# A change to a kernel

A Trainium2 kernel in raw Bass. Each change is traced through the code before it is run; then its result is given, and at the end why.

## The inputs

From the reference program:

~~~python
D_MODEL = 2048
BATCH = 1
SEQ = 256
DEPTH = 1
N_MIXERS = 4
Q_BLOCK = 128
EPS = 1e-6
FOX_HEADS = 16
FOX_HEAD_DIM = D_MODEL // FOX_HEADS
LRU_WIDTH = 2688
LRU_BLOCKS = 16
LRU_BLOCK_DIM = LRU_WIDTH // LRU_BLOCKS
CONV_WIDTH = 4
LRU_C = 8.0
SB_HEADS = 16
SB_HEAD_DIM = D_MODEL // SB_HEADS
MLSTM_HEADS = 4
MLSTM_QK_DIM = D_MODEL // 2 // MLSTM_HEADS
MLSTM_V_DIM = D_MODEL // MLSTM_HEADS
MLSTM_CHUNK = 64
MLSTM_M_INIT = -1e30
D_FF = 4 * D_MODEL
N_ATT_HEADS = 8
HEAD_DIM = 128
ATT_WIDTH = N_ATT_HEADS * HEAD_DIM
MOBA_BLOCK = 256
MOBA_TOPK = 3
Q_CHUNK = 128
N_SGU_GROUPS = 8
SGU_GROUP_DIM = 128
SGU_WIDTH = N_SGU_GROUPS * SGU_GROUP_DIM
SGU_CHUNK = 128
IN_SPLITS = (ATT_WIDTH, ATT_WIDTH, ATT_WIDTH, ATT_WIDTH,
             SGU_WIDTH, SGU_WIDTH, SGU_WIDTH,
             D_MODEL, D_MODEL)
IN_WIDTH = 4 * ATT_WIDTH + 3 * SGU_WIDTH + 2 * D_MODEL
NEG_INF = -1e30
_drawn_inputs = setup_inputs
def setup_inputs(seed=0):
    out = dict(first_inputs(seed))
    for name, value in second_inputs(seed + 1).items():
        if name != "x":
            out[name + "_2"] = value
    return out
def setup_inputs(seed=0):
    import zlib
    import numpy as np
    out = dict(_drawn_inputs(seed))
    spreads = {}
    factors = {'norm_g_2': 8.0,
     'q_norm_g_2': 25.024,
     'k_norm_g_2': 26.042,
     'sgu_norm_g_2': 27.012,
     'b_spatial_2': 4.703}
    for name, (base, spread) in spreads.items():
        noise = np.random.default_rng([zlib.crc32(name.encode()), seed]).standard_normal(out[name].shape)
        drawn = base * np.exp(spread * noise) if base else spread * noise
        out[name] = __import__('jax').numpy.asarray(drawn.astype(out[name].dtype))
    for name, factor in factors.items():
        out[name] = (out[name] * factor).astype(out[name].dtype)
    return out
~~~

## The kernel

This version passes the check below. Parts that the changes do not touch are left out, as marked.

~~~python
import collections
from contextlib import ExitStack
import concourse.bass as bass
from concourse import mybir
ALU = mybir.AluOpType
ACT = mybir.ActivationFunctionType
AX = mybir.AxisListType
F32 = mybir.dt.float32
F32R = mybir.dt.float32r
P = 128
TOK = 256
NT = TOK // P
D = 2048
KT = D // P
# ... lines 15 to 18 left out
RING = 4
TILE_CHUNKS = 2
GROUP_CHUNKS = 8
GROUP_COLS = 512
WIDE_CHUNKS = 16
# ... lines 24 to 32 left out
OUT_WIDE = 2
# ... lines 34 to 51 left out
GROUPS_BEFORE = {"fox_v": 0, "fox_out": 4, "mlp_head": 8, "mlp": 10, "qkv": 19, "gates": 24, "proj_b": 32,
                 "proj_a": 36, "out": 40}
RES_ADDS = [(0, 0, 256), (0, 256, 512), (0, 512, 1024), (1, 0, 512), (1, 512, 1024), (0, 1024, 1536),
# ... lines 55 to 65 left out
def build(nc, stream, x, x_turned, fox_w_f, fox_b_f, norm_rows, norm_cols, w_spatial, b_spatial, head_cols, out):
    fox_scratch = nc.dram_tensor("cum_rows", (FOX_HEADS, TOK), F32, kind="Internal").ap()
    with ExitStack() as ctx:
        def sb(name, shape, dt=F32):
            return ctx.enter_context(nc.sbuf_tensor(name, shape, dt))
        def sem(name):
            return ctx.enter_context(nc.semaphore(name))
# ... lines 73 to 101 left out
        cols = sb("cols", [P, 3, KT])
# ... lines 103 to 119 left out
        group_sum = wide[:, 0:NT * D].rearrange("p (t n) -> p t n", t=NT)
# ... lines 121 to 153 left out
        h_part = [gate_flat[:, 2048 + n * 512:2560 + n * 512] for n in range(4)]
# ... lines 155 to 175 left out
        bank = [ctx.enter_context(nc.psum_tensor(f"bank{n}", [P, 512], F32)) for n in range(8)]
# ... lines 177 to 182 left out
        out_bank = [bank[2:6], [bank[0], bank[6], bank[7], bank[1]]]
# ... lines 184 to 203 left out
        chunk_done = sem("chunk_done")
        half_group_done = sem("half_group_done")
# ... lines 206 to 284 left out
        join_step = sem("join_step")
# ... lines 286 to 301 left out
        vb_sums = sem("vb_sums")
# ... lines 303 to 331 left out
        out_ready = sem("out_ready")
        stored = sem("stored")
        block = ctx.enter_context(nc.Block())
        @block.sync
        def _(sp):
            def load(c, slot):
                sp.dma_start(raw[:, slot, :],
# ... lines 339 to 341 left out
            def load_res(n):
                block_cols = slice(n * GROUP_COLS, (n + 1) * GROUP_COLS)
                sp.dma_start(res[:, :, block_cols], x_rows[:, :, block_cols]).then_inc(res_in[n], 16)
            def load_turned(n):
                k0, k1 = TURNED_BLOCKS[n]
                here = slice(4096 + k0 * TOK if n else 4080, 4096 + k1 * TOK)
                there = slice(16 + k0 * TOK if n else 0, 16 + k1 * TOK)
                sp.dma_start(gate_flat[:, here], x_turned[:, there]).then_inc(x_feat_in[n], 16)
            def load_half(c, half):
                half_cols = slice(half * GROUP_COLS, (half + 1) * GROUP_COLS)
                sp.dma_start(raw[:, c, half_cols], stream[c, :, half_cols]).then_inc(first_landed[2 * c + half], 16)
# ... lines 353 to 361 left out
            load(3, 3)
            load_turned(5)
            for j in range(1, 4):
                for slot in range(RING):
                    sp.wait_ge(lo_ready, j * RING + (slot + 1 - RING))
                    load(j * RING + slot, slot)
                    if (j, slot) in ((1, 0), (1, 1)):
                        load_turned(6 + slot)
                    if (j * RING + slot) in (6, 8, 10, 12):
                        load_res((j * RING + slot - 6) // 2)
            with sp.Fori(4, N_CHUNKS // RING) as j:
                for slot in range(RING):
                    sp.wait_ge(lo_ready, j * RING + (slot + 1 - RING))
                    load(j * RING + slot, slot)
# ... lines 376 to 386 stand in the diff
                pe.wait_ge(tile_taken[b], taken + 1)
                for half in range(TILE_CHUNKS):
                    pe.wait_ge(hi_ready, c + (half + 1))
                    for k in range(8):
                        pe.matmul(tile_sum[b][:, :], w_hi[:, slot + half, k * P:(k + 1) * P],
                                  h_both[:, 8 * half + k, :], start=half == 0 and k == 0, stop=False)
                for half in range(TILE_CHUNKS):
                    pe.wait_ge(lo_ready, c + (half + 1))
                    for k in range(8):
                        mm = pe.matmul(tile_sum[b][:, 0:TOK], w_lo[:, slot + half, k * P:(k + 1) * P],
                                       h_both[:, 8 * half + k, 0:TOK], start=False, stop=half == 1 and k == 7)
                    mm.then_inc(chunk_done, 1)
            def group_chunk(c, slot, j, dst, x_hi, x_lo, chunks=GROUP_CHUNKS, k0=0):
                pe.wait_ge(lo_ready, c + 1)
                last = j == chunks - 1
                steps = [(k, t) for k in range(2) for t in range(NT)]
                if last:
                    steps = [(k, t) for t in range(NT) for k in range(2)]
                for k, t in steps:
                    w = slice(k * GROUP_COLS, (k + 1) * GROUP_COLS)
                    tt = slice(t * P, (t + 1) * P)
                    parts = ((x_hi, w_hi), (x_lo, w_hi), (x_hi, w_lo))
                    for n, (xt, wt) in enumerate(parts):
                        mm = pe.matmul(dst[t][:, :], xt[:, k0 + 2 * j + k, tt], wt[:, slot, w],
                                       start=j == 0 and k == 0 and n == 0, stop=last and k == 1 and n == 2)
                    if last and k == 1 and t == 0:
                        mm.then_inc(half_group_done, 1)
                mm.then_inc(chunk_done, 1)
            def half_chunk(c, slot, j, dst, x_hi, x_lo, t, between={}):
                pe.wait_ge(lo_ready, c + 1)
                tt = slice(t * P, (t + 1) * P)
                for k in range(2):
                    if k in between:
                        between[k]()
                    w = slice(k * GROUP_COLS, (k + 1) * GROUP_COLS)
                    parts = ((x_hi, w_hi), (x_lo, w_hi), (x_hi, w_lo))
                    for n, (xt, wt) in enumerate(parts):
                        mm = pe.matmul(dst[t][:, :], xt[:, 2 * j + k, tt], wt[:, slot, w],
                                       start=j == 0 and k == 0 and n == 0,
                                       stop=j == GROUP_CHUNKS - 1 and k == 1 and n == 2)
                if t == 1:
                    mm.then_inc(chunk_done, 1)
                elif j == GROUP_CHUNKS - 1:
                    mm.then_inc(half_group_done, 1)
# ... lines 431 to 444 left out
            def opening_chunk(j):
                def products(k, xt, wt, first=False):
                    w = slice(k * GROUP_COLS, (k + 1) * GROUP_COLS)
                    for t in range(NT):
                        mm = pe.matmul(group_bank[0][t][:, :], xt[:, 2 * j + k, t * P:(t + 1) * P], wt[:, j % RING, w],
                                       start=first, stop=False)
                    return mm
                if j < HALVED_CHUNKS:
                    for k in range(2):
# ... lines 454 to 465 left out
                        mm = products(k, h_hi, w_lo)
                else:
# ... lines 468 to 473 left out
                    for k in range(2):
                        mm = products(k, h_hi, w_lo)
                mm.then_inc(chunk_done, 1)
# ... lines 477 to 484 left out
            def turn_step(norm, s):
# ... lines 486 to 489 left out
                for k in range(2):
                    for n, t in enumerate(tokens):
                        f0 = j * 256 + k * P
                        mm = pe.transpose(turn_cols(norm, s, k)[:, n * P:(n + 1) * P], res[:, t, f0:f0 + P],
                                          ident[:, :])
                mm.then_inc(xt_done, 1)
# ... lines 496 to 509 left out
            def first_groups(c, taken, norm, before={}):
                def h_in(s):
                    pe.wait_ge(h_ready, step_count(norm, s) + 1)
                def half_by_parts(j, t):
                    def products(xt, wt, first=False):
                        for k in range(2):
                            mm = pe.matmul(group_bank[0][t][:, :], xt[:, 2 * j + k, t * P:(t + 1) * P],
                                           wt[:, j, k * GROUP_COLS:(k + 1) * GROUP_COLS],
                                           start=first and k == 0, stop=False)
                        return mm
# ... lines 520 to 522 left out
                    if t == 0 and j == 3:
# ... lines 524 to 526 left out
                        mm = products(h_hi, w_lo)
                    else:
# ... lines 529 to 531 left out
                        mm = products(h_lo, w_hi)
                    if t == 1:
                        mm.then_inc(chunk_done, 1)
# ... lines 535 to 551 left out
            def scores(n):
# ... lines 553 to 555 left out
                pe.matmul(score[:, P:384], q_head[:, P:TOK], k_head[:, :], start=True,
                          stop=True).then_inc(s_done, 1)
            def turn_probs(n):
                pe.wait_ge(prob_ready, 2 * n + 2)
                for b in range(3):
                    mm = pe.transpose(turned[:, b * P:(b + 1) * P], prob[:, b * P:(b + 1) * P], ident[:, :])
                mm.then_inc(t_done, 1)
            def weigh_values(n):
# ... lines 564 to 567 left out
                pe.matmul(pv_sum[:, 0:TOK], v_head[:, 0, :], probT[:, 0:TOK], start=True, stop=False)
                pe.matmul(pv_sum[:, P:TOK], v_head[:, 1, :], probT[:, TOK:384], start=False,
# ... lines 570 to 573 left out
            for k in range(KT):
                mm = pe.matmul(turned[:, :], f_cols[:, k, :], h_both[:, k, :], start=k == 0, stop=k == KT - 1)
            mm.then_inc(f_done, 1)
            def rows_of_rstd(norm):
                pe.wait_ge(diag_ready, norm)
                for t in range(NT):
                    mm = pe.matmul(score[:, t * P:(t + 1) * P], ones[:, :], rstd_diag[:, t, :],
                                   start=True, stop=True)
                mm.then_inc(rows_done, 1)
            def turn_gates():
                pe.wait_ge(f_rows_ready, 2)
                for t in range(NT):
                    mm = pe.matmul(turned[:, 256 + 16 * t:272 + 16 * t], f_rows[:, t * P:(t + 1) * P], f_fold,
                                   start=True, stop=True)
                mm.then_inc(f_turned, 1)
# ... lines 589 to 592 left out
            for b in range(NT):
                pe.matmul(turned[0:FOX_HEADS, 0:TOK], f_log[:, b, :], tri[:, b, :], start=b == 0, stop=b == 1)
            pe.matmul(turned[:, 256:272], tri[:, 0, 0:P], f_log[:, 0, :], start=True, stop=True)
            pe.matmul(turned[:, 272:288], tri[:, 0, P:TOK], f_log[:, 0, :], start=True, stop=False)
            pe.matmul(turned[:, 272:288], tri[:, 1, P:TOK], f_log[:, 1, :], start=False,
# ... lines 598 to 624 left out
            def turn_head(g):
# ... lines 626 to 628 left out
                for b in range(2):
                    for q in range(2):
                        for t in range(NT):
                            f0 = g * GROUP_COLS + (2 * b + q) * P
                            mm = pe.transpose(bank[6 + b][:, q * TOK + t * P:q * TOK + (t + 1) * P],
                                              head_h[:, t, f0:f0 + P], ident[:, :])
                    mm.then_inc(head_turned, 1)
# ... lines 636 to 644 left out
                else:
                    pe.wait_ge(ff_ready, g * 16 + kt - 7)
            def cols_of(n):
                return slice(n * GROUP_COLS, (n + 1) * GROUP_COLS)
            def product(dst, x_parts, w_parts, start=False, stop=False):
                pe.matmul(dst[:, :], x_parts[0], w_parts[0], start=start, stop=False)
                pe.matmul(dst[:, :], x_parts[1], w_parts[0], start=False, stop=False)
                return pe.matmul(dst[:, :], x_parts[0], w_parts[1], start=False, stop=stop)
            def w_block(slot, n):
                return [part[:, slot, cols_of(n)] for part in (w_hi, w_lo)]
            def wide_chunk(c, j, kt, plain, x, bank_free={}, final=False):
                first, last = j == 0, j == WIDE_CHUNKS - 1
                pe.wait_ge(lo_ready, c + j + 1)
                for t in range(NT):
                    for n in range(2):
                        if first and 2 * t + n in bank_free:
                            bank_free[2 * t + n]()
                        x_block = [part[:, kt, t * P:(t + 1) * P] for part in x]
                        mm = product(plain[2 * t + n], x_block, w_block(j % RING, n), first, last)
                        if last and final and (t, n) == (1, 0):
                            mm.then_inc(half_group_done, 1)
                    if last and t == 0:
                        mm.then_inc(half_group_done, 1)
                mm.then_inc(chunk_done, 1)
            def seven_products(c, j, q, w, plain, seven, x, forms, x_formed, pairs=SEVEN_PAIRS):
                kt = 2 * pairs[q]
                slot = j % RING
                first, last = q == 0, q == len(pairs) - 1
                def x_block(k, t):
                    return [part[:, kt + k, t * P:(t + 1) * P] for part in x]
                def x_form(f):
                    return [part[:, q, f, :] for part in (forms.x_hi, forms.x_lo)]
                def w_form(f):
                    return [part[:, f, :] for part in (forms.w_hi, forms.w_lo)]
                pe.wait_ge(lo_ready, c + j + 1)
                product(seven[0], x_block(0, 0), w_block(slot, 0), first, last)
                pe.wait_ge(x_form_ready, x_formed + q + 1)
                product(seven[1], x_form(0), w_block(slot, 1), first, last).then_inc(chunk_done, 1)
                pe.wait_ge(lo_ready, c + j + 2)
                product(plain[0], x_block(1, 0), w_block(slot + 1, 0))
                product(plain[1], x_form(3), w_block(slot + 1, 1)).then_inc(chunk_done, 1)
                pe.wait_ge(form_lo_ready, steps_before(w) + q + 1)
                product(seven[3], x_form(2), w_form(1), first, last)
                product(seven[2], x_form(1), w_form(0), first, last)
                product(plain[2], x_block(1, 1), w_form(2)).then_inc(forms_done, 1)
            def joined(w):
                pe.wait_ge(join_step, 8 * w + 2)
            def fifth_read(w):
                return lambda: pe.wait_ge(join_step, 8 * w + 4)
            def wide_group(g, n):
                c = FIRST["mlp"] + g * 64 + 32 + 16 * n
                w = 2 * g + n
                plain, seven = plain_bank[n], seven_bank[n]
# ... lines 698 to 701 left out
                for j in range(0, WIDE_CHUNKS, 2):
# ... lines 703 to 705 left out
                    if j in SEVEN_AT:
                        if w:
                            pe.wait_ge(join_step, 8 * w)
# ... lines 709 to 711 left out
                        seven_products(c, j, SEVEN_AT.index(j), w, plain, seven, (a_hi, a_lo), mlp_forms, STEPS * g)
                        continue
                    tiles_read = {2 + b: lambda b=b: pe.wait_ge(tile_taken[b], g * 8 + 21) for b in range(2)}
                    for k in range(2):
                        wide_chunk(c, j + k, 2 * pair + k, plain, (a_hi, a_lo),
                                   tiles_read if n == 0 else {3: fifth_read(w - 1)})
            def qkv_group(i):
                c = FIRST["qkv"] + 16 + 16 * i
                w = WIDE_GROUPS + i
                plain, seven = h_bank[i % 2], h_seven[i % 2]
# ... lines 722 to 725 left out
                for j in range(0, WIDE_CHUNKS, 2):
                    pair = PAIR_ORDER[j // 2]
                    if j in SEVEN_AT:
                        if i:
                            pe.wait_ge(join_step, 8 * w)
                        else:
                            pe.wait_ge(group_taken[1], 8)
                        seven_products(c, j, SEVEN_AT.index(j), w, plain, seven, (h_hi, h_lo), qkv_forms,
                                       STEPS * FF_GROUPS)
                        continue
                    for k in range(2):
                        wide_chunk(c, j + k, 2 * pair + k, plain, (h_hi, h_lo),
# ... lines 738 to 752 left out
            pe.wait_ge(join_step, 8 * WIDE_GROUPS)
# ... lines 754 to 762 left out
            with pe.Fori(0, 4) as i:
                for b in range(2):
                    pe.wait_ge(w_s_ready, 1)
                    pe.wait_ge(vb_head_ready, i * 2 + (b + 1))
                    for t in range(NT):
                        mm = pe.matmul(mix_bank[b][:, t * P:(t + 1) * P], vb_head[b][:, t, :], one(w_s, i * 2 + b),
                                       start=True, stop=True)
                    mm.then_inc(mix_done, 1)
# ... lines 771 to 776 left out
            def gate_head(h, b, taken, first):
# ... lines 778 to 780 left out
                for j in range(GROUP_CHUNKS):
                    group_chunk(c + j, j % RING, j, gate_bank[b], h_hi, h_lo)
                    if j == 1:
                        if not first:
                            weigh_values(n - 1)
                        pe.wait_ge(qk_norm_ready, h * 2 + 2)
                        for q in range(4):
                            mm = pe.transpose(turned[:, q * P:(q + 1) * P], qk_norm[:, q, :], ident[:, :])
                        mm.then_inc(qk_turned, 1)
# ... lines 790 to 792 left out
            pe.wait_ge(join_step, 8 * (WIDE_GROUPS + QKV_WIDE))
# ... lines 794 to 800 left out
            def turn_merged(n):
# ... lines 802 to 804 left out
                for b in range(2):
                    for q in range(2):
                        for t in range(NT):
                            f0 = (2 * b + q) * P
                            mm = pe.transpose(bank[6 + b][:, q * TOK + t * P:q * TOK + (t + 1) * P],
                                              merged[n % 2][:, t, f0:f0 + P], ident[:, :])
                    mm.then_inc(merged_turned, 1)
# ... lines 812 to 824 left out
            def out_group(i):
# ... lines 826 to 831 left out
                for j in range(0, WIDE_CHUNKS, 2):
# ... lines 833 to 835 left out
                    if j in OUT_AT[i]:
                        if i:
                            pe.wait_ge(out_ready, 4)
# ... lines 839 to 852 left out
        def _(act):
            def split(c, slot, lap):
                act.wait_ge(chunk_done, c + 1)
# ... lines 856 to 880 left out
            def fox_att_hi(n):
                act.wait_ge(pv_done, n + 1)
                nc.scalar.activation(one(a_hi, n), pv_sum[:, 0:TOK], ACT.Copy).then_inc(att_hi, 1)
# ... lines 884 to 886 left out
            act.dma_start(cols[:, :, :], norm_cols).then_inc(cols_in, 16)
# ... lines 888 to 901 left out
            def first_half(c, half):
                half_cols = slice(half * GROUP_COLS, (half + 1) * GROUP_COLS)
                act.wait_ge(first_landed[2 * c + half], 16)
# ... lines 905 to 966 left out
            def group_squares(c, g, n, sums, done):
                act.wait_ge(half_group_done, GROUPS_BEFORE["fox_out"] + n + 1)
                for t in range(NT):
                    if t == 1:
                        act.wait_ge(chunk_done, c + GROUP_CHUNKS)
# ... lines 972 to 1009 left out
            def fox_square(t):
                if t == 0:
                    act.wait_ge(half_group_done, GROUPS_BEFORE["fox_out"] + 4)
                else:
                    act.wait_ge(chunk_done, FIRST["fox_out"] + 32)
# ... lines 1015 to 1023 left out
            def keep_head(g):
# ... lines 1025 to 1029 left out
                for t in range(NT):
                    half = head_h[:, t, g * GROUP_COLS:(g + 1) * GROUP_COLS]
                    nc.scalar.activation(half, half, ACT.Square).then_inc(head_squared, 1)
# ... lines 1033 to 1079 left out
            def first_part(w, forms, seven):
# ... lines 1081 to 1083 left out
                if w == WIDE_GROUPS + QKV_WIDE + 1:
                    act.wait_ge(out_ready, 4)
                nc.scalar.activation(forms.part[0], seven[0][:, :], ACT.Copy).then_inc(form_hi_ready, 1)
            def wide_splits(g, n):
                c = FIRST["mlp"] + g * 64 + 32 + 16 * n
                w = 2 * g + n
                for j in range(WIDE_CHUNKS):
# ... lines 1091 to 1093 left out
            def scale_addends(w, t):
                for n in range(2):
                    block = 2 * t + n
                    act.wait_ge(join_step, 8 * w + block + 5)
                    nc.scalar.activation(addend[block], addend[block], ACT.Copy,
# ... lines 1099 to 1101 left out
            def ff_square(n, t):
# ... lines 1103 to 1109 left out
                nc.scalar.activation(junk, group_sum[:, t, n * GROUP_COLS:(n + 1) * GROUP_COLS],
# ... lines 1111 to 1157 left out
            def vb_in(n):
                act.wait_ge(rstd_ready, 3)
                for t in range(NT):
# ... lines 1161 to 1163 left out
                    if m >= 2:
                        act.wait_ge(vb_sums, m - 1)
# ... lines 1166 to 1192 left out
            def qkv_squares(i, block, half):
                t, n = divmod(block, 2)
                if half == 0:
                    act.wait_ge(join_step, 8 * (WIDE_GROUPS + i) + block + 5)
                    if 4 * i + block >= 2:
                        act.wait_ge(qkv_sq, 4 * i + block - 1)
                for head in range(2 * half, 2 * half + 2):
                    at = i * 8 + 4 * n + head
                    ins = nc.scalar.activation(gelu_a[:, n, head * P:(head + 1) * P],
                                               h_part[block][:, head * P:(head + 1) * P], ACT.Square,
                                               scale=rstd[:, t:t + 1], accum_out=head_sq[:, t, at:at + 1])
                if half == 1:
                    ins.then_inc(qkv_sq, 1)
            def qkv_scale(i, block):
                t, n = divmod(block, 2)
                act.wait_ge(join_step, 8 * (WIDE_GROUPS + i) + block + 5)
                start = i * 1024 + n * GROUP_COLS
                nc.scalar.activation(qkv[:, t, start:start + GROUP_COLS], h_part[block], ACT.Copy,
                                     scale=rstd[:, t:t + 1]).then_inc(qkv_in, 1)
            def qkv_part(i, at):
                block, piece = divmod(at, 3)
                if piece < 2:
                    qkv_squares(i, block, piece)
# ... lines 1216 to 1223 stand in the diff
                        for at in parts_after.get(j, ()):
                            qkv_part(i - 1, at)
            for block in range(4):
                qkv_scale(QKV_WIDE - 1, block)
            def uz_chunks(base, i, b):
                return (FIRST["sgu_uz"] + base * 16 + (i * 4 + 2 * b),
                        i + (FIRST["sgu_uz"] // RING + base * 4 + 1))
            act.wait_ge(forms_done, STEPS * (WIDE_GROUPS + QKV_WIDE))
            with act.Fori(0, 4) as i:
                for b in range(2):
                    g = i * 2 + b
                    c, lap = uz_chunks(0, i, b)
                    split(c, 2 * b, lap)
                    act.wait_ge(uz_scaled, g + 1)
# ... lines 1238 to 1262 left out
            def gate_head(h, b, first):
# ... lines 1264 to 1268 left out
                nc.scalar.activation(q_head[:, :], turned[:, 0:TOK], ACT.Copy,
                                     scale=hscale[:, 0:1]).then_inc(q_ready, 1)
                if not first:
# ... lines 1272 to 1290 left out
            def merged_to_hi(n):
                for b in range(2):
                    act.wait_ge(merged_turned, 2 * n + b + 1)
                    for q in range(2):
                        nc.scalar.activation(h_hi[:, 4 * n + 2 * b + q, :], bank[6 + b][:, q * TOK:(q + 1) * TOK],
# ... lines 1296 to 1315 left out
            for j in range(4, WIDE_CHUNKS):
                wide_split(c, w, j, out_forms, out_seven[0], OUT_AT[0])
            for j in range(WIDE_CHUNKS - RING):
                wide_split(c + 16, w + 1, j, out_forms, out_seven[1], OUT_AT[1])
        @block.vector
        def _(dve):
# ... lines 1322 to 1339 left out
            def soften(n, add):
                dve.wait_ge(s_done, n + 1)
                nc.vector.tensor_tensor(logit[:, :], score[:, 0:384], add[:, :], ALU.add).then_inc(logit_ready, 1)
# ... lines 1343 to 1355 left out
            def fox_att_lo(n):
                dve.wait_ge(att_hi, n + 1)
                nc.vector.tensor_tensor(one(a_lo, n), pv_sum[:, 0:TOK], one(a_hi, n).bitcast(F32),
                                        ALU.subtract).then_inc(att_ready, 1)
            def add_halves(dst, bank_rows):
                return nc.vector.tensor_reduce(dst, bank_rows[:, :].rearrange("p (s t) -> p t s", s=2), AX.X,
                                               ALU.add)
# ... lines 1363 to 1368 left out
            def scale_of_rows(norm):
                dve.wait_ge(sumsq_ready, 8 * norm + 8)
                nc.vector.tensor_reduce(sq_all[:, :], sq_sum[:, :, :], AX.X, ALU.add).then_inc(mean_ready, 1)
# ... lines 1372 to 1376 left out
            def keep_rows(n):
                dve.wait_ge(rows_done, n)
                nc.vector.tensor_copy(rstd_rows[:, :], score[:, 0:TOK]).then_inc(rows_ready, 1)
            def keep_v(n):
                g = n % 2
                dve.wait_ge(chunk_done, FIRST["fox_v"] + 8 * (n + 1))
                cols_n = slice(n * GROUP_COLS, (n + 1) * GROUP_COLS)
                for t in range(NT):
                    nc.vector.tensor_scalar(fox_v[:, t, cols_n], group_bank[g][t][:, :], rstd[:, t:t + 1], None,
# ... lines 1386 to 1388 left out
            def first_half(c, half):
                half_cols = slice(half * GROUP_COLS, (half + 1) * GROUP_COLS)
                if c == 0 and half == 0:
                    dve.wait_ge(opening_step, 1)
                else:
                    dve.wait_ge(first_hi, 2 * c + half)
# ... lines 1395 to 1433 left out
            nc.vector.tensor_tensor(f_fold, ident[0:3 * FOX_HEADS, 0:FOX_HEADS],
                                    ident[0:3 * FOX_HEADS, 2 * FOX_HEADS:3 * FOX_HEADS], ALU.add).then_inc(f_rows_ready, 1)
# ... lines 1436 to 1439 left out
            for t in range(NT):
                nc.vector.scalar_tensor_tensor(out=f_z[:, t, :], in0=turned[:, 256 + 16 * t:272 + 16 * t],
                                               scalar=rstd[:, t:t + 1], in1=b_f[:, t, :], op0=ALU.mult,
                                               op1=ALU.add).then_inc(f_z_ready, 1)
# ... lines 1444 to 1457 left out
            nc.vector.tensor_scalar(cum_neg, turned[0:FOX_HEADS, 0:TOK], -1.0, None, ALU.mult).then_inc(cum_ready, 1)
            nc.vector.tensor_copy(cum_cols[:, :, :],
                                  turned[:, 256:288].rearrange("p (t h) -> p t h", t=NT)).then_inc(cum_ready, 1)
            def fox_head(h, heads_before):
                c = FIRST["fox_qk"] + h * 4
                rest(c, 0)
                dve.wait_ge(chunk_done, c + 2)
# ... lines 1465 to 1476 left out
                dve.wait_ge(chunk_done, c + 4)
# ... lines 1478 to 1491 left out
            def total_squares(t):
                nc.vector.tensor_reduce(sq_all[:, t:t + 1], sq_sum[:, t, :], AX.X, ALU.add).then_inc(post_mean, 1)
            def next_rest(k):
                rest(k, k % RING)
            def add_res(norm, n):
                t, start, end = RES_ADDS[n]
                cols_n = slice(start, end)
# ... lines 1499 to 1502 left out
                nc.vector.scalar_tensor_tensor(out=res[:, t, cols_n], in0=group_sum[:, t, cols_n],
                                               scalar=post_rstd[:, t:t + 1], in1=res[:, t, cols_n],
                                               op0=ALU.mult, op1=ALU.add).then_inc(res_added, 1)
# ... lines 1506 to 1535 left out
            def fox_gain(n, t):
                cols_n = slice(n * GROUP_COLS, (n + 1) * GROUP_COLS)
                dve.wait_ge(group_sq, 2 * n + t + 1)
                nc.vector.tensor_tensor(group_sum[:, t, cols_n], group_bank[n % 2][t][:, :],
                                        rowg[:, cols_n], ALU.mult).then_inc(group_gained, 1)
# ... lines 1541 to 1567 left out
            def mlp_tiles(g, i):
                c = FIRST["mlp"] + g * 64
                for b in range(2):
# ... lines 1571 to 1576 left out
                    dve.wait_ge(chunk_done, c_b + 2)
# ... lines 1578 to 1597 left out
            def x_forms(g, q):
# ... lines 1599 to 1602 left out
                nc.vector.tensor_tensor(s1, a21, a22, ALU.add).then_inc(x_form_step, 1)
# ... lines 1604 to 1615 left out
            def w_blocks(slot):
# ... lines 1617 to 1638 left out
            def plain_drain(w, c, t, n, plain, half_groups, part):
                block = 2 * t + n
                if t == 0:
                    dve.wait_ge(half_group_done, half_groups)
                else:
                    dve.wait_ge(chunk_done, c + WIDE_CHUNKS)
                dve.wait_ge(join_step, 8 * w + 4)
                nc.vector.tensor_tensor(part[block], part[block], plain[block][:, :], ALU.add).then_inc(join_step, 1)
# ... lines 1647 to 1652 left out
            def join_seven(w, seven, part):
# ... lines 1654 to 1658 left out
                nc.vector.tensor_tensor(part[1], part[0], p6, ALU.add).then_inc(join_step, 1)
                if mlp_again:
                    dve.wait_ge(added[1][0], 16 * w)
                dve.wait_ge(join_step, 8 * w + 1)
                nc.vector.tensor_tensor(part[2], part[1], p7, ALU.add).then_inc(join_step, 1)
                dve.wait_ge(join_step, 8 * w + 2)
                nc.vector.tensor_tensor(part[1], part[1], p5, ALU.add).then_inc(join_step, 1)
                if mlp_again:
                    dve.wait_ge(added[1][1], 16 * w)
                nc.vector.tensor_tensor(part[3], part[2], p5, ALU.add).then_inc(join_step, 1)
# ... lines 1669 to 1686 left out
            def wide_join(c, w, seven, part):
                rests(c + 12, range(2))
                join_seven(w, seven, part)
# ... lines 1690 to 1697 left out
            def add_half(g, n, b, t):
                c = FIRST["mlp"] + g * 64
                if t == 0:
                    dve.wait_ge(half_group_done, GROUPS_BEFORE["mlp"] + WIDE_GROUPS + n - 1)
                else:
                    dve.wait_ge(chunk_done, c + (n * 8 + 40))
                dve.wait_ge(added[t][n - 2], 16 * (WIDE_GROUPS - 1))
                dst = group_sum[:, t, bass.ds(n * GROUP_COLS, GROUP_COLS)]
                nc.vector.scalar_tensor_tensor(out=dst, in0=group_bank[b][t][:, :],
                                               scalar=rstd_sq[:, t:t + 1], in1=dst, op0=ALU.mult,
                                               op1=ALU.add).then_inc(ff_sum_ready, 1)
# ... lines 1709 to 1713 left out
            def ff_gain(n, t):
                cols_n = slice(n * GROUP_COLS, (n + 1) * GROUP_COLS)
                dve.wait_ge(ff_sq, (2 * t + n if n < 2 else 2 * n + t) + 1)
                nc.vector.tensor_tensor(group_sum[:, t, cols_n], group_sum[:, t, cols_n],
                                        rowg[:, cols_n], ALU.mult).then_inc(group_gained, 1)
# ... lines 1719 to 1766 left out
            def h_forms(q, lap=0):
# ... lines 1768 to 1773 left out
                for b in range(2):
                    kt = 2 * pair + b
                    nc.vector.tensor_tensor(h_sum[b], h_hi[:, kt, :].bitcast(F32), h_lo[:, kt, :].bitcast(F32),
                                            ALU.add).then_inc(x_form_step, 1)
# ... lines 1778 to 1781 left out
                nc.vector.tensor_tensor(s1, a21, a22, ALU.add).then_inc(x_form_step, 1)
# ... lines 1783 to 1792 left out
            dve.wait_ge(chunk_done, c)
# ... lines 1794 to 1805 left out
            def vb_cubes(n, t):
                m = 2 * n + t
                dve.wait_ge(vb_sq1, m + 1)
                nc.vector.tensor_scalar(gelu_b[:, t, :], gelu_a[:, t, :], GELU_CUBE, 1.0, ALU.mult,
                                        ALU.add).then_inc(vb_step, 1)
# ... lines 1811 to 1813 left out
            def vb_gelus(n):
                cols_n = slice(n * GROUP_COLS, (n + 1) * GROUP_COLS)
                for t in range(NT):
                    dve.wait_ge(vb_tanh, 2 * n + t + 1)
                    nc.vector.scalar_tensor_tensor(out=vb[:, t, cols_n], in0=gelu_a[:, t, :], scalar=1.0,
                                                   in1=vb[:, t, cols_n], op0=ALU.add,
                                                   op1=ALU.mult).then_inc(vb_gelu, 1)
            def vb_totals(n):
                for t in range(NT):
                    dve.wait_ge(vb_sq2, 2 * n + t + 1)
                    nc.vector.tensor_reduce(vb_sq[:, t, 4 * n:4 * n + 4],
                                            gelu_a[:, t, :].rearrange("p (h d) -> p h d", h=4), AX.X,
                                            ALU.add).then_inc(vb_sums, 1)
            for t in range(NT):
                vb_cubes(0, t)
            next_rest(c + 12)
            vb_gelus(0)
            next_rest(c + 13)
            keep_rows(2)
            vb_totals(0)
            next_rest(c + 14)
            next_rest(c + 15)
            outer_sums(STEPS * WIDE_GROUPS, c + 20, 0, qkv_forms)
            inner_sum(STEPS * WIDE_GROUPS, 0, qkv_forms)
            last_sum(STEPS * WIDE_GROUPS, 0, qkv_forms)
            next_rest(c + 16)
            vb_cubes(1, 0)
            next_rest(c + 17)
            form_rest(STEPS * WIDE_GROUPS, qkv_forms, WIDE_GROUPS)
            vb_cubes(1, 1)
# ... lines 1844 to 1854 stand in the diff
                    qkv_drain(QKV_WIDE - 1, t, n)
            dve.wait_ge(qkv_in, 4 * QKV_WIDE)
            dve.wait_ge(rows_ready, 2)
            def scale_tile(b, c, g):
                dve.wait_ge(chunk_done, c + 2)
                add_halves(uz_x[b], tile_sum[b]).then_inc(uz_summed, 1)
                dve.wait_ge(uz_summed, g + 1)
                dve.sem_inc(tile_taken[b], 1)
                nc.vector.tensor_tensor(uz_x[b], uz_x[b], rstd_rows[:, :], ALU.mult).then_inc(uz_scaled, 1)
                dve.wait_ge(uz_scaled, g + 1)
            with dve.Fori(0, 4) as i:
                for b in range(2):
                    g = i * 2 + b
                    c = FIRST["sgu_uz"] + (i * 4 + 2 * b)
# ... lines 1869 to 1871 left out
                    nc.vector.tensor_scalar(uz_b[b], uz_a[b], GELU_CUBE, 1.0, ALU.mult, ALU.add).then_inc(uz_step, 1)
# ... lines 1873 to 1876 left out
                    nc.vector.scalar_tensor_tensor(out=one(u_gelu, g), in0=uz_b[b], scalar=1.0,
                                                   in1=uz_x[b], op0=ALU.add, op1=ALU.mult).then_inc(u_ready, 1)
            dve.wait_ge(scale_made, 2)
            dve.wait_ge(sgu_in, 32)
            with dve.Fori(0, 4) as i:
                for b in range(2):
# ... lines 1883 to 1885 left out
                    for t in range(NT):
                        nc.vector.scalar_tensor_tensor(out=mixed[:, t * P:(t + 1) * P],
                                                       in0=mix_bank[b][:, t * P:(t + 1) * P], scalar=hscale[:, 2:3],
                                                       in1=one(b_s, g), op0=ALU.mult,
                                                       op1=ALU.add).then_inc(mixed_ready, 1)
# ... lines 1891 to 1896 left out
                    nc.vector.scalar_tensor_tensor(out=uz_b[b], in0=uz_a[b], scalar=1.0, in1=uz_x[b],
                                                   op0=ALU.add, op1=ALU.mult).then_inc(zb_silu, 1)
# ... lines 1899 to 1905 left out
            with dve.Fori(0, 4) as i:
                for b in range(2):
# ... lines 1908 to 1912 left out
                    nc.vector.scalar_tensor_tensor(out=one(za_silu, g), in0=uz_a[b], scalar=1.0,
                                                   in1=uz_x[b], op0=ALU.add, op1=ALU.mult).then_inc(za_ready, 1)
                    rest(c + 1, 2 * b + 1)
            def moba_gated(n):
                dve.wait_ge(pv_done, n + 1)
                nc.vector.scalar_tensor_tensor(out=att_f[:, :], in0=pv_sum[:, 0:TOK], scalar=0.5,
# ... lines 1919 to 1926 left out
            def gate_head(h, first):
# ... lines 1928 to 1931 left out
                nc.vector.tensor_scalar(k_head[:, :], turned[:, TOK:2 * TOK], hcols[:, 1:2], None,
                                        ALU.mult).then_inc(k_ready, 1)
                if not first:
# ... lines 1935 to 1937 left out
                if not first:
# ... lines 1939 to 1949 left out
            for n in range(4):
# ... lines 1951 to 1956 left out
                cols_n = slice(n * GROUP_COLS, (n + 1) * GROUP_COLS)
                cols_b = slice(D + n * GROUP_COLS, D + (n + 1) * GROUP_COLS)
                dve.wait_ge(gate_ready, 2 * (4 + n) + 2)
                for t in range(NT):
                    nc.vector.scalar_tensor_tensor(out=merge_b[:, t, cols_n], in0=gate[:, t, cols_b], scalar=1.0,
                                                   in1=gate_bank[n % 2][t][:, :], op0=ALU.add,
# ... lines 1963 to 1965 left out
            def merged_to_lo(n):
                for b in range(2):
                    dve.wait_ge(merged_hi, 4 * n + 2 * b + 2)
                    for q in range(2):
                        kt = 4 * n + 2 * b + q
                        nc.vector.scalar_tensor_tensor(out=h_lo[:, kt, :], in0=bank[6 + b][:, q * TOK:(q + 1) * TOK],
# ... lines 1972 to 1974 left out
            for n in range(4):
# ... lines 1976 to 1979 left out
                cols_n = slice(n * GROUP_COLS, (n + 1) * GROUP_COLS)
                if n >= 2:
                    dve.wait_ge(merged_turned, 2 * n - 2)
                for t in range(NT):
                    nc.vector.scalar_tensor_tensor(out=merged[n % 2][:, t, :], in0=gate[:, t, cols_n], scalar=1.0,
                                                   in1=gate_bank[n % 2][t][:, :], op0=ALU.add,
# ... lines 1986 to 1988 left out
                for t in range(NT):
                    nc.vector.tensor_tensor(merged[n % 2][:, t, :], merged[n % 2][:, t, :], merge_b[:, t, cols_n],
                                            ALU.add).then_inc(merged_f, 1)
            c = FIRST["out"]
            w = WIDE_GROUPS + QKV_WIDE
            def out_block(i, t, n):
                start = i * 1024 + n * GROUP_COLS
                return slice(start, start + GROUP_COLS)
            def add_rows(i):
                dve.wait_ge(join_step, 8 * (w + i) + 4)
                for block in range(4):
                    t, n = divmod(block, 2)
                    nc.vector.tensor_tensor(h_part[block], h_part[block], res[:, t, out_block(i, t, n)],
                                            ALU.add).then_inc(join_step, 1)
            def out_drain(i, t, n):
                block = 2 * t + n
                if t == 0:
                    dve.wait_ge(half_group_done, GROUPS_BEFORE["out"] + i + 1)
                elif i == 1 and n == 0:
                    dve.wait_ge(half_group_done, GROUPS_BEFORE["out"] + 3)
                else:
                    dve.wait_ge(chunk_done, c + 16 * i + WIDE_CHUNKS)
                dve.wait_ge(join_step, 8 * (w + i) + block + 5)
                nc.vector.tensor_tensor(group_sum[:, t, out_block(i, t, n)], h_part[block], out_bank[i][block][:, :],
                                        ALU.add).then_inc(out_ready, 1)
# ... lines 2014 to 2017 left out
            for j in range(2, RING):
                rest(c + j, j)
            h_forms_lo(0, 1)
            h_forms(1, 1)
            h_forms_lo(1, 1)
            wide_step(c, w, 0, out_forms, None, OUT_AT[0])
            wide_step(c, w, 1, out_forms, None, OUT_AT[0])
            rests(c + 12, range(2))
            join_seven(w, out_seven[0], h_part)
            rests(c + 12, range(2, RING))
            add_rows(0)
            wide_step(c + 16, w + 1, 0, out_forms, lambda t, n: out_drain(0, t, n), OUT_AT[1])
            wide_step(c + 16, w + 1, 1, out_forms, None, OUT_AT[1])
            rests(c + 24, range(2))
# ... lines 2032 to 2040 stand in the diff
            nc.gpsimd.memset(ident[:, :], 0.0).then_inc(consts_made, 1)
            pool.wait_ge(consts_made, 2)
            nc.gpsimd.affine_select(out=ident[:, :], in_=ident[:, :], compare_op=ALU.not_equal, fill=1.0, base=0,
                                    pattern=[[-1, P]], channel_multiplier=1).then_inc(consts_made, 1)
            nc.gpsimd.memset(ones[:, :], 1.0).then_inc(consts_made, 1)
            nc.gpsimd.memset(f_zero.bitcast(F32), 0.0).then_inc(f_zeroed, 1)
            def pow_norm(dst, n, var, ready):
                nc.gpsimd.tensor_scalar(mean_sq[:, :], sq_all[:, :], 1.0 / D, EPS, ALU.mult,
                                        ALU.add).then_inc(var, 1)
                pool.wait_ge(var, n)
                nc.gpsimd.tensor_tensor(dst[:, :], mean_sq[:, :], half_neg[:, 0:2], ALU.pow).then_inc(ready, 1)
            pool.wait_ge(consts_made, 4)
            nc.gpsimd.memset(mask[:, :], 0.0).then_inc(consts_made, 1)
            pool.wait_ge(consts_made, 5)
            for b in (0, 2):
# ... lines 2056 to 2060 left out
            nc.gpsimd.affine_select(out=tri, in_=tri, compare_op=ALU.is_ge, fill=0.0, base=0,
                                    pattern=[[-P, NT], [1, TOK]], channel_multiplier=-1).then_inc(consts_made, 1)
# ... lines 2063 to 2069 left out
            pool.dma_start(rowg[:, :], norm_rows[0:1, :].broadcast_to([P, D])).then_inc(rowg_in, 16)
# ... lines 2071 to 2073 left out
            pool.dma_start(cum_rows.rearrange("p h t -> p (h t)"),
                           fox_scratch.rearrange("(o h) t -> o (h t)", o=1).broadcast_to([P, FOX_HEADS * TOK])
# ... lines 2076 to 2078 left out
            def stage_fox(h, first):
                if not first:
                    pool.wait_ge(logit_ready, h)
                c0, c1 = [one(cum_cols[:, t:t + 1, :].rearrange("p a h -> p h a"), h) for t in range(NT)]
                rows = one(cum_rows, h)
                nc.gpsimd.tensor_tensor(bias[:, 0:P], rows[:, 0:P], c0.broadcast_to([P, P]),
                                        ALU.add).then_inc(bias_step, 1)
                nc.gpsimd.tensor_tensor(bias[:, P:384], rows, c1.broadcast_to([P, TOK]),
                                        ALU.add).then_inc(bias_step, 1)
                pool.wait_ge(bias_step, h * 2 + 2)
                nc.gpsimd.tensor_tensor(bias[:, :], bias[:, :], mask[:, :], ALU.add).then_inc(bias_ready, 1)
                if not first:
# ... lines 2091 to 2095 left out
            def pow_post(n):
                t = n % 2
                pool.wait_ge(post_mean, n + 1)
                nc.gpsimd.tensor_scalar(mean_sq[:, t:t + 1], sq_all[:, t:t + 1], 1.0 / D, EPS, ALU.mult,
                                        ALU.add).then_inc(post_var, 1)
# ... lines 2101 to 2106 left out
            nc.gpsimd.memset(wide[:, 0:NT * D], 0.0).then_inc(zeroed, 1)
            pool.wait_ge(mean_ready, 2)
            pow_norm(rstd, 2, var_ready, rstd_ready)
            def add_up(w, t, n, src):
                start = 1024 * (w % 2) + GROUP_COLS * n
                pool.dma_start(group_sum[:, t, start:start + GROUP_COLS], src,
                               accum_op=ALU.add).then_inc(added[t][n], 16)
# ... lines 2114 to 2120 left out
            pool.dma_start(rowg[:, :], norm_rows[1:2, :].broadcast_to([P, D])).then_inc(rowg_in, 16)
# ... lines 2122 to 2130 left out
            pool.wait_ge(vb_sums, 4)
            nc.gpsimd.tensor_scalar(vb_sq[:, :, :], vb_sq[:, :, :], 0.25 / P, EPS, ALU.mult,
                                    ALU.add).then_inc(head_step, 1)
# ... lines 2134 to 2138 left out
            def rows_by_head(dst, src, r, h):
                for t in range(NT):
                    s = src[:, t, bass.ds(h * P, P)]
                    c = r[:, t, bass.ds(h, 1)].broadcast_to([P, P])
                    ins = nc.gpsimd.tensor_tensor(dst[:, t, :], s, c, ALU.mult)
# ... lines 2144 to 2153 left out
            nc.gpsimd.tensor_scalar(head_sq[:, :, :], head_sq[:, :, :], 1.0 / P, EPS, ALU.mult,
                                    ALU.add).then_inc(head_step, 1)
# ... lines 2156 to 2160 left out
            def stage_moba(h, first):
                if not first:
# ... lines 2163 to 2165 left out
                if first:
# ... lines 2167 to 2188 left out
def kernel(**inputs):
# ... lines 2190 to 2196 left out
    fox_q = feature_tiles(fox[:, 0:D]).reshape(FOX_HEADS, TILE_CHUNKS, P, CHUNK)
    fox_k = feature_tiles(fox[:, D:2 * D]).reshape(FOX_HEADS, TILE_CHUNKS, P, CHUNK)
    parts = [
        token_groups(fox[:, 2 * D:3 * D]),
# ... lines 2201 to 2203 left out
    for g in range(FF_GROUPS):
# ... lines 2205 to 2207 left out
        parts += [feature_tiles(w1[:, g * D + head:(g + 1) * D])]
# ... lines 2209 to 2240 left out
~~~

## The check

Each version is built for the chip and then run in the instruction-level simulator with its race detector on. The run must end, and the outputs must be finite and agree with the reference within bounds. A version can fail by a data race, a semaphore race, a deadlock, NaN or inf, wrong values, a read of memory that it has not written, or a refusal by the build. The simulator fills memory that was never written with NaN and refuses most reads of bytes that still belong to an earlier tile.

## Change 1, to the kernel above

~~~diff
--- before.py
+++ after.py
@@ -376,11 +376,13 @@
             for i in range(OUT_WIDE):
                 for t in range(NT):
                     for k in range(2):
-                        n = 2 * i + k
+                        rows, start = slice(t * P, (t + 1) * P), (2 * i + k) * GROUP_COLS
                         sp.wait_ge(out_ready, 4 * i + 2 * t + k + 1)
-                        cols_n = slice(n * GROUP_COLS, (n + 1) * GROUP_COLS)
-                        sp.dma_start(out[0, t * P:(t + 1) * P, cols_n], group_sum[:, t, cols_n]).then_inc(stored, 16)
-            sp.wait_ge(stored, 16 * 4 * NT)
+                        end = start + (TOK if (i, t, k) == (1, 1, 1) else GROUP_COLS)
+                        sp.dma_start(out[0, rows, start:end], group_sum[:, t, start:end]).then_inc(stored, 16)
+            sp.wait_ge(out_ready, 4 * OUT_WIDE + 1)
+            sp.dma_start(out[0, P:, D - TOK:], group_sum[:, 1, D - TOK:]).then_inc(stored, 16)
+            sp.wait_ge(stored, 16 * (4 * NT + 1))
         @block.tensor
         def _(pe):
             def feature_tile(c, slot, taken, b):
@@ -1216,8 +1218,9 @@
                 else:
                     qkv_scale(i, block)
             parts_after = {0: (0, 1), 2: (2, 3), 3: (4, 5), 6: (6, 7), 7: (8, 9), 10: (10, 11)}
-            act.wait_ge(vb_sums, 4)
             for i in range(QKV_WIDE):
+                if i == 1:
+                    act.wait_ge(vb_sums, 4)
                 for j in range(0 if i else RING, WIDE_CHUNKS):
                     wide_split(c + 16 + 16 * i, WIDE_GROUPS + i, j, qkv_forms, h_seven[i % 2])
                     if i:
@@ -1844,11 +1847,12 @@
             next_rest(c + 18)
             vb_gelus(1)
             next_rest(c + 19)
-            vb_totals(1)
             for i in range(QKV_WIDE):
                 for q in range(0 if i else 1, STEPS):
                     wide_step(c + 16 + 16 * i, WIDE_GROUPS + i, q, qkv_forms,
                               (lambda t, n: qkv_drain(i - 1, t, n)) if i and q == 0 else None)
+                    if i == 0 and q == 1:
+                        vb_totals(1)
                 wide_join(c + 16 + 16 * i, WIDE_GROUPS + i, h_seven[i % 2], h_part)
             for t in range(NT):
                 for n in range(2):
@@ -2032,9 +2036,15 @@
             join_seven(w + 1, out_seven[1], h_part)
             rests(c + 24, range(2, RING))
             add_rows(1)
-            for t in range(NT):
-                for n in range(2):
-                    out_drain(1, t, n)
+            for block in range(3):
+                t, n = divmod(block, 2)
+                out_drain(1, t, n)
+            for half in range(2):
+                dve.wait_ge(chunk_done, c + 2 * WIDE_CHUNKS)
+                dve.wait_ge(join_step, 8 * (w + 1) + 8)
+                cols = slice(half * TOK, (half + 1) * TOK)
+                nc.vector.tensor_tensor(group_sum[:, 1, D - GROUP_COLS:][:, cols], h_part[3][:, cols],
+                                        out_bank[1][3][:, cols], ALU.add).then_inc(out_ready, 1)
         @block.gpsimd
         def _(pool):
             nc.gpsimd.memset(half_neg[:, :], -0.5).then_inc(consts_made, 1)
~~~

### Trace

1. Hunks in order.
 - SP: the last block's store is cut into two 256-column DMAs. A ninth wait on `out_ready` is added, and the final `stored` target becomes 16 * 9.
 - ACT: `act.wait_ge(vb_sums, 4)` moves from before the qkv loop to the start of trip i = 1.
 - DVE: `vb_totals(1)` moves from before the qkv loop to after `wide_step` i = 0, q = 1. It touches `gelu_a`, `vb_sq` and `vb_sums`.
 - DVE tail: blocks 0 to 2 keep `out_drain`. Block 3 becomes two adds on column halves of `h_part[3]`, `out_bank[1][3]` (which is `bank[1]`) and `group_sum`.

2. `out_ready` counts. Group 0 gives 4 through `out_drain(0, t, n)`. The tail then gives 3 from `for block in range(3)` and 2 from `for half in range(2)`, so 9 in all. SP waits for `4 * i + 2 * t + k + 1`: first 1, then 2, a middle one (1,0,0) at 5, and the last (1,1,1) at 8. The extra wait is `4 * OUT_WIDE + 1` = 9. Value 8 is reached by half 0 and value 9 by half 1. The other users, PE and ACT, wait for 4, which is still group 0. Every printed increment comes from DVE; the Trainium skill's PSUM page states that VectorE's queue is strict FIFO. The increments are attached to the adds that produce the data, so each value has a definite producer.

3. Stored ranges. For (1,1,1), `start` = 3 * 512 = 1536 and `end` = 1536 + 256 = 1792, on token tile 1. The ninth DMA takes `D - TOK` = 1792 to 2048 on rows `P:` = 128 to 256. For (0,0,0) the range is 0 to 512 on rows 0 to 128; for (0,1,1) it is 512 to 1024 on rows 128 to 256. All 2048 columns of both row tiles are written once. Can the eighth DMA read `group_sum` while DVE writes half 1? It reads columns 1536 to 1791, and half 1 writes 1792 to 2047, so those byte ranges are disjoint.

4. The end of the run. Nine DMAs give 9 * 16 = 144, and SP waits for `16 * (4 * NT + 1)` = 16 * 9 = 144. The Trainium skill warns that several DMAs sharing one semaphore make intermediate values ambiguous. Only the total is awaited here, and it needs every DMA's full 16.

5. Waits of the split drain. `out_drain(1, 1, 1)` has block 3; neither special branch applies, so it waited for `chunk_done` at `c + 16 * 1 + 16` and for `join_step` at `8 * (w + 1) + 3 + 5`. The new lines wait for `c + 2 * WIDE_CHUNKS` = c + 32 and `8 * (w + 1) + 8`, which are equal values. `c` and `w` are the DVE variables set just above as `FIRST["out"]` and the group index. Block 2 keeps its `GROUPS_BEFORE["out"] + 3` wait.

6. Operands of the new adds. For half 0, `cols` is 0:256 and for half 1 it is 256:512. `group_sum[:, 1, D - GROUP_COLS:]` is [128, 512], then sliced to [128, 256]; `h_part[3]` is gate_flat 3584 to 4096, sliced likewise. `bank[1]` is the only PSUM input, which is legal for VectorE. Its last matmul increments `chunk_done`, so the c + 32 wait covers both the data and the bank collision.

7. New Python names. `rows`, `start` and `end` in SP shadow nothing printed there. `block` in DVE hides the Block object, but the decorators run in the enclosing scope. `cols` in DVE now names a local, while `cols = sb("cols", [P, 3, KT])` exists outside. Does DVE code read the tensor earlier under that bare name? If so, the lookup would fail while building. The printed DVE lines before it use names such as `cols_n` and `cols_b`, not the bare `cols`; the tensor's printed use is `act.dma_start(cols[:, :, :], norm_cols)` on ACT. Its readers are left out, so this remains an unseen risk.

8. `vb_totals(1)` and ACT. Could DVE now wait on something that ACT issues only after `vb_sums` reaches 4? `vb_totals(1)` waits for `vb_sq2` 3 and 4. In the passing code those values had to be met before ACT could get past its wait for 4, so ACT's squares precede the qkv loop. ACT in trip 0 no longer stops, so DVE's q = 1 step can get its splits. DVE reaches q = 1 in trip 0, runs `vb_totals(1)`, and later finishes the trip; ACT meets the wait at i = 1 without DVE needing ACT's i = 1 work first. That rules out a circular wait here. `vb_in` with m = 2 and 3 waits for sums 1 and 2, both from `vb_totals(0)`, which has not moved.

9. Does `gelu_a` lose protection? ACT's overwriting is in `qkv_squares`, reached by `qkv_part(i - 1, at)` only under `if i:`. The first is at i = 1, j = 0, and the moved wait stands before that. So both reductions of `vb_totals(1)` end before the first square lands in `gelu_a`. In trip 0 ACT calls only `wide_split`, whose body is left out; its form buffers cannot be placed from printed lines. The q = 0 form work on `qkv_forms` already ran before `vb_totals(1)` in the old order.

10. Is `vb_totals(1)` run exactly once? The outer trip i = 0 takes q from 1 to STEPS - 1, and the guard is `i == 0 and q == 1`. The out part uses steps of four chunks. Here chunks c+16 to c+19 are handled before the loop and `rests(c + 12, ...)` comes in the join, leaving four to eleven for q = 1 and 2. So STEPS = 3 fits and the guard is met once.

11. Pool's `pool.wait_ge(vb_sums, 4)` merely passes later. It reads `vb_sq` after both reductions. Its later consumer, PE's `vb_head_ready` wait, is in the mix loop after the qkv groups. No printed line makes trip 0 depend on that Pool work.

12. Weighing. No printed line gives a race, a cycle or a wrong count. The riskiest memory change is the later read of `gelu_a`, closed by `if i == 1: act.wait_ge(vb_sums, 4)`. The riskiest unseen item is the local `cols`, which only omitted lines could turn into a build failure. The forecast is a pass.

Verdict before the run: it passes the check (chance of passing: 75 in 100).

### Result

The version passed the check.

## Why change 1 passed

A near version failed with a data race:

~~~text
PsumBankConflict: PSUM bank conflict (core 0): DVE READ(bank1) and the earlier PE WRITE(bank1) both use PSUM bank 1, partitions 0-31, and nothing orders them: the earlier instruction is PE instruction #8659 and engine DVE is only synchronized with PE instructions through #8656.
Prior Instruction I-7682 :  PE Matmult out=[dt.float32@bank1_set+256:[[512, 128], [1, 256]]] in=[dt.float32r@w_lo_set+3840:[[4096, 128], [1, 256]], dt.float32r@h_both_set+7808:[[8192, 128], [1, 128]]] start_tensor_calc=False stop_tensor_calc=True tile_size=(128, 128) tile_position=(0, 0)  update:S[chunk_done]++1
[cut]
~~~

From that version to this one:

~~~diff
--- before.py
+++ after.py
@@ -663,11 +663,5 @@
                             bank_free[2 * t + n]()
                         x_block = [part[:, kt, t * P:(t + 1) * P] for part in x]
-                        dst, w_blocks = plain[2 * t + n], w_block(j % RING, n)
-                        if last and final and (t, n) == (1, 1):
-                            product(dst[:, 0:TOK], x_block, [part[:, 0:TOK] for part in w_blocks]).then_inc(half_group_done, 1)
-                            mm = product(dst[:, TOK:GROUP_COLS], x_block,
-                                         [part[:, TOK:GROUP_COLS] for part in w_blocks], False, True)
-                        else:
-                            mm = product(dst, x_block, w_blocks, first, last)
+                        mm = product(plain[2 * t + n], x_block, w_block(j % RING, n), first, last)
                         if last and final and (t, n) == (1, 0):
                             mm.then_inc(half_group_done, 1)
@@ -2047,8 +2041,5 @@
                 out_drain(1, t, n)
             for half in range(2):
-                if half == 0:
-                    dve.wait_ge(half_group_done, GROUPS_BEFORE["out"] + 4)
-                else:
-                    dve.wait_ge(chunk_done, c + 2 * WIDE_CHUNKS)
+                dve.wait_ge(chunk_done, c + 2 * WIDE_CHUNKS)
                 dve.wait_ge(join_step, 8 * (w + 1) + 8)
                 cols = slice(half * TOK, (half + 1) * TOK)
~~~

The likeliest place to break is the split drain of `out_bank[1][3]`, which is `bank[1]`. Both halves wait `dve.wait_ge(chunk_done, c + 2 * WIDE_CHUNKS)`. That increment sits on the last matmul of the final out chunk, which is also the last PE write into `bank[1]` there, so DVE reads the bank only after PE has finished with it.

The near version split that last product. Its first three matmuls covered columns 0 to 255 and incremented `half_group_done`; three more wrote columns 256 to 511 and incremented `chunk_done`. The only PE signal that DVE's half 0 waited for was `half_group_done` at `GROUPS_BEFORE["out"] + 4`. The message fits: DVE is synchronized through PE #8656, while #8659, three later, writes at `bank1_set+256` with `update:S[chunk_done]++1`. The columns are disjoint, but the bank is shared.

The rule comes from the message and from the Trainium skill's PSUM page: accesses by different engines must be ordered per bank and 32-partition quadrant, and disjoint columns do not help. On a chip that page reports a collision error and wrong data.

The moved `vb_totals(1)` stays safe because ACT's `if i == 1: act.wait_ge(vb_sums, 4)` precedes the first printed qkv square into `gelu_a`.

The trace in hindsight. The forecast was right. Steps 5 and 6 decided it: equal `chunk_done` waits for both halves, covering "both the data and the bank collision". Steps 8 and 9 close the moved reduction on printed lines, save for the left-out body of `wide_split` and step 8's appeal to the passing code. Step 10 rests on a guess: "STEPS = 3 fits" and the four-chunk steps come from left-out lines; the printed lines give one call at i = 0, q = 1 if STEPS is at least 2. Step 8's use of `vb_in` also leans on a partly left-out body. The pass settles step 7's doubt about the local name `cols`, and shows that the moved wait causes no deadlock in the simulator.

To carry over. When a drain of a PSUM bank is split by columns, check that even the first part waits for the last matmul into that bank and its quadrants, unless the later matmuls wait for that part's read: otherwise an earlier semaphore covering only its own columns leaves a bank conflict.
